# A change to a kernel

A Trainium2 kernel in raw Bass. Each change is traced through the code before it is run; then its result is given, and at the end why.

## The inputs

From the reference program:

~~~python
D_MODEL = 2048
BATCH = 1
SEQ = 256
DEPTH = 1
EPS = 1e-6
NSA_HEAD_DIM = 128
NSA_HEADS = D_MODEL // 256
NSA_KV_GROUPS = 2
NSA_HPG = NSA_HEADS // NSA_KV_GROUPS
NSA_WIDTH = NSA_HEADS * NSA_HEAD_DIM
NSA_KV_WIDTH = NSA_KV_GROUPS * NSA_HEAD_DIM
CMP_BLOCK = 32
CMP_STRIDE = 16
SLC_BLOCK = 64
SLC_TOPK = 16
WINDOW = 512
Q_BLOCK = 128
SEL_BIG = 1e6
RWKV_HEAD_DIM = 64
RWKV_HEADS = D_MODEL // 128
RWKV_WIDTH = RWKV_HEADS * RWKV_HEAD_DIM
W_RANK = 64
A_RANK = 64
G_RANK = 160
LNX_EPS = 64e-5
NSA_COLS = NSA_WIDTH + 6 * NSA_KV_WIDTH + 3 * NSA_HEADS
RWKV_COLS = 3 * RWKV_WIDTH + W_RANK + A_RANK + G_RANK
IN_COLS = NSA_COLS + RWKV_COLS
MIX_WIDTH = NSA_WIDTH + RWKV_WIDTH
MEM_TOKENS = 256
MEM_HEADS = 4
MEM_HEAD_DIM = D_MODEL // MEM_HEADS
N_GROUPS = 4
EXPERTS_PER_GROUP = 8
N_EXPERTS = N_GROUPS * EXPERTS_PER_GROUP
TOP_K_INNER = 2
EXPERT_FF = 256
kernel_name = "hymba_nsa_rwkv7_hiermoe_layer"
~~~

The reference program's inputs, by name, type and shape:

~~~text
x: float32 [1, 256, 2048]
mem: float32 [1, 256, 2048]
ln1_g: float32 [1, 2048]
w_in: float32 [1, 2048, 5944]
cmp_pos_k: float32 [1, 32, 128]
cmp_w1_k: float32 [1, 4096, 128]
cmp_w2_k: float32 [1, 128, 128]
cmp_pos_v: float32 [1, 32, 128]
cmp_w1_v: float32 [1, 4096, 128]
cmp_w2_v: float32 [1, 128, 128]
nsa_norm_g: float32 [1, 1024]
rwkv_mu: float32 [1, 3360]
rwkv_w0: float32 [1, 1024]
rwkv_w_up: float32 [1, 64, 1024]
rwkv_a0: float32 [1, 1024]
rwkv_a_up: float32 [1, 64, 1024]
rwkv_g_up: float32 [1, 160, 1024]
rwkv_k_k: float32 [1, 1024]
rwkv_k_a: float32 [1, 1024]
rwkv_r_k: float32 [1, 16, 64]
rwkv_lnx_g: float32 [1, 1024]
rwkv_lnx_b: float32 [1, 1024]
w_out: float32 [1, 2048, 2048]
ln_mem_g: float32 [1, 2048]
ln2_g: float32 [1, 2048]
wq_mem: float32 [1, 2048, 2048]
wk_mem: float32 [1, 2048, 2048]
wv_mem: float32 [1, 2048, 2048]
wo_mem: float32 [1, 2048, 2048]
ln3_g: float32 [1, 2048]
router_group_w: float32 [1, 2048, 4]
router_group_b: float32 [1, 4]
router_expert_w: float32 [1, 2048, 32]
router_expert_b: float32 [1, 32]
moe_w_gate: float32 [1, 32, 2048, 256]
moe_w_up: float32 [1, 32, 2048, 256]
moe_w_down: float32 [1, 32, 256, 2048]
lnf_g: float32 [2048]
~~~

## The kernel

This version passes the check below. Parts that the changes do not touch are left out, as marked.

~~~python
from contextlib import ExitStack
# ... lines 2 to 7 stand in the diff
AX = mybir.AxisListType
P = 128
T, D = 256, 2048
NT = T // P
NC = D // P
EPS = 1e-6
HD = 128
NH, NG = 8, 2
CMP, STRIDE = 32, 16
# ... lines 17 to 23 left out
RW = 1024
MH, MHD = 4, 512
NGR, EPG, NE, FF = 4, 8, 32, 256
CAP = 64
# ... lines 28 to 34 stand in the diff
        self.sem, self.steps, self.n = sem, list(steps), 0
        self.value = {k: i + 1 for i, k in enumerate(self.steps)}
        assert len(self.value) == len(self.steps)
    def at(self, key):
        return self.sem, self.value[key]
    def mark(self, key):
        assert self.steps[self.n] == key, (self.steps[self.n], key)
        self.n += 1
        return self.sem, 1
def decoder_layer(nc, x_in, mem, ln1_g, w_in, cmp_pos_k, cmp_w1_k, cmp_w2_k, cmp_pos_v, cmp_w1_v,
# ... lines 45 to 47 left out
                  router_expert_w, router_expert_b, moe_w_gate, moe_w_up, moe_w_down, lnf_g, out):
    ctx = ExitStack()
    with ctx:
        def sem(name):
# ... lines 52 to 57 stand in the diff
                self.at, self.end = start, end
            def take(self, *dims):
                n = 1
                for d in dims:
                    n *= d
                assert self.at + n <= self.end, (self.at, n, self.end)
                v = arena[:, self.at:self.at + n]
                self.at += n
                if len(dims) == 1:
                    return v
                names = "abcde"[:len(dims)]
                kw = {c: d for c, d in zip(names[1:], dims[1:])}
                return v.rearrange(f"p ({' '.join(names)}) -> p {' '.join(names)}", **kw)
# ... lines 71 to 77 stand in the diff
        prm = fixed.take(2 * P)
        prm2 = fixed.take(25)
        hm = fixed.take(4)
        rms_s = fixed.take(2)
        rms_r = fixed.take(2)
# ... lines 83 to 89 stand in the diff
        x_slot = ring[:, 0, :].rearrange("p (t d) -> p t d", t=NT)
        r1 = Region(start, ARENA)
        qT = r1.take(NH, T)
# ... lines 93 to 95 left out
        nsa_end = r1.at
# ... lines 97 to 126 left out
        keep2 = r2.at
# ... lines 128 to 142 left out
        mem_slot = ring[:, MEM_SLOT, :].rearrange("p (t d) -> p t d", t=NT)
        r3 = Region(keep2, ARENA)
        r3b = Region(start, ARENA)
# ... lines 146 to 170 stand in the diff
        rw = r5.take(NC, 36)
        rb = r5.take(36)
        lg = r5.take(2, 36)
        gd_, ge, geq, goh = (r5.take(2, NGR) for _ in range(4))
        rmax, rtop, pg, m2, e2, w1_, w2_ = (r5.take(2) for _ in range(7))
        d8, eq8, o1, o2, c8 = (r5.take(2, EPG) for _ in range(5))
        rtmp = r5.take(2, NE)
        routed, comb, posm = (r5.take(2, NE) for _ in range(3))
        wtie = r5.take(EPG)
        otmp = r5.take(4)
        otick = r5.take(8)
        cpair, kval = r5.take(NPAIR), r5.take(16)
        oflag, oinc, oslot, ones48, qval, pval = (r5.take(48) for _ in range(6))
        olist = r5.take(32)
# ... lines 185 to 192 stand in the diff
            0, 16, 32, 48, 56, 64, 72, 80, 88, 96, 104)
        c_mu, c_posk, c_posv = 128, 156, 188
        def col(i):
            return prm[:, i:i + 1]
        bank = [ctx.enter_context(nc.psum_tensor(f"bank{i}", [P, 512], F32)) for i in range(8)]
        def b2(i, n=2):
            return bank[i][:, :].rearrange("p (a b) -> p a b", a=n)
# ... lines 200 to 217 left out
        for g in range(NGRP):
            first = len(units)
# ... lines 220 to 238 left out
        index = {k: i for i, (k, _, _) in enumerate(units)}
        LOOPS = (("wout", w_out[0]), ("wq", wq_mem[0]), ("wo", wo_mem[0]))
        NLU = D // UC
# ... lines 242 to 248 stand in the diff
        s_up = sem("up_loaded")
        s_gl = [sem("wd_ad_loaded"), sem("gate_weights_loaded")]
        s_w2 = sem("w2_loaded")
        s_x = sem("x_loaded")
        s_late = sem("late_params_loaded")
# ... lines 254 to 263 left out
        order = {u: n for n, u in enumerate(proj)}
        last_in = [u for u in proj if u < index["w1k"]][-1]
        TOKMAJOR = {("vs", 0), ("vw", 0)} | {("mv", i) for i in range(8)}
        pe_proj = Progress(sem("pe_projected"), proj)
        act_proj = Progress(sem("act_projection_copied"), proj)
        pool_c = Progress(sem("pool_constants"), ["clear", "ident", "masks", "nsa", "moe"])
        pe_c = Progress(sem("pe_params"), ["prm"])
        dve_c = Progress(sem("dve_params"), ["prm", "mixm", "gds"])
        act_c = Progress(sem("act_params"), ["tm"])
        LV = range(1, 6)
        pe_rw = Progress(sem("pe_rwkv"), [
# ... lines 275 to 279 left out
        act_rw = Progress(sem("act_rwkv"), [
# ... lines 281 to 292 left out
        pool_rw = Progress(sem("pool_rwkv"), [
            k for g in range(NGRP) for k in
            [("X0", g, 0), ("X0", g, 1)] + [("AM", g, lv, tt) for lv in LV for tt in range(2)]])
        NORMS = ("n1", "nm", "na", "n2", "n3")
        fills = {k: (4 if k == "na" else 8) for k in NORMS}
        act_n = Progress(sem("act_norm"), [k for n in NORMS + ("nf",) for k in [(n, "sq"), (n, "sqrt")]])
        dve_n = Progress(sem("dve_norm"), [k for n in NORMS for k in
                                           [(n, "var"), (n, "xn")] + [(n, "out", f) for f in range(fills[n])]]
                         + [("nf", "var"), ("nf", "out")])
        pe_n = Progress(sem("pe_norm"), [(n, f) for n in NORMS for f in range(fills[n])])
        HT = [(h, tt) for h in range(NH) for tt in range(NT)]
        NHT = len(HT)
        pe_a = Progress(sem("pe_nsa"), ["h", "kv"] + [
# ... lines 306 to 308 left out
        dve_a = Progress(sem("dve_nsa"), ["cube", "gelu", "kcmp"] + [
            k for i in range(NHT + 1) for k in
            ([("m", i)] if i < NHT else []) + ([("p", i - 1)] if i > 0 else [])])
        act_a = Progress(sem("act_nsa"), ["hc", "th"] + [
# ... lines 313 to 315 left out
        pool_a = Progress(sem("pool_nsa"), ["blk"])
        pe_loop = sem("pe_loop")
        out_loop = sem("loop_copied")
        pe_m = Progress(sem("pe_mem"), [k for h in range(MH) for k in
                                        [("s", h, 0), ("s", h, 1), ("t", h), ("o", h)]])
        dve_m = Progress(sem("dve_mem"), [k for h in range(MH) for k in
                                          [("m", h, 0), ("m", h, 1), ("p", h, 0), ("p", h, 1)]])
# ... lines 323 to 337 stand in the diff
                return pe_n.at(("n1", 7))
            if key == "mem":
# ... lines 340 to 347 left out
        def flat(ap):
            return ap.rearrange("p a b -> p (a b)")
        block = ctx.enter_context(nc.Block())
        @block.sync
        def _(sp):
            def load(u):
                key, src, c0 = units[u]
# ... lines 355 to 359 left out
                dst = unit_kc(s)
                if key in ("x", "mem"):
                    src = (x_in if key == "x" else mem)[0].rearrange("(t p) d -> p t d", p=P)
                    dst = slot(s).rearrange("p (t d) -> p t d", t=NT)
                elif key in ("w1k", "w1v"):
                    w1 = (cmp_w1_k if key == "w1k" else cmp_w1_v)[0]
                    src = w1.rearrange("(l d) f -> d l f", d=HD)
                    dst = slot(s).rearrange("p (l f) -> p l f", l=CMP)
                elif key == "misc":
                    sp.dma_start(dst[:, :, P:2 * P], win[:, :, R0 + 3 * RW:R0 + 3 * RW + P]).then_inc(s_gl[0], 16)
                    src, dst = win[:, :, R0 + 3 * RW + P:R0 + 3 * RW + 2 * P], dst[:, :, 0:P]
                elif key == "misc2":
                    sp.dma_start(dst[:, :, 0:24], win[:, :, 2560:2584]).then_inc(s_gl[1], 16)
                    src, dst = win[:, :, R0 + 3 * RW + 256:R0 + 3 * RW + 288], dst[:, :, 32:64]
                else:
                    src = wcols(src, c0)
# ... lines 376 to 381 left out
            for w, r, n in rows:
                src = (rwkv_r_k[0].rearrange("(a b) d -> a (b d)", b=2) if w is None
# ... lines 384 to 419 left out
            for n, (_, w) in enumerate(LOOPS):
                wv_ = w.rearrange("(c p) n -> p c n", p=P)
                if n == 0:
                    for s in range(RING):
                        if units[loop_first - RING + s][0] != "pad":
                            sp.wait_ge(*freed(loop_first - RING + s))
                        sp.dma_start(unit_kc(s), wv_[:, :, s * UC:s * UC + UC]).then_inc(ring_full[s], 16)
                with sp.Fori(1 if n == 0 else 0, NLU // RING) as i:
                    for s in range(RING):
                        sp.wait_ge(pe_loop, n * NLU + s + 1 - RING + RING * i)
                        sp.dma_start(unit_kc(s), wv_[:, :, bass.ds((RING * i + s) * UC, UC)])\
# ... lines 431 to 470 stand in the diff
        @block.tensor
        def _(pe):
            def project(u, m):
                key = units[u][0]
                b, s, half, c = bank[order[u] % 2], u % RING, m // NC, m % NC
                if m == 0:
# ... lines 477 to 479 left out
                    if order[u] >= 2:
                        pe.wait_ge(*act_proj.at(proj[order[u] - 2]))
                    if key == ("mk", 0):
                        pe.wait_ge(*dve_n.at(("nm", "out", 7)))
# ... lines 484 to 796 left out
            pe.wait_ge(*dve_n.at(("n3", "out", 7)))
# ... lines 798 to 802 left out
            pe.wait_ge(*dve_r.at("routed"))
            pe.matmul(bank[3][:, 0:NE], strictU, routed[:, 0, 0:NE], start=True, stop=True)
            pe.matmul(bank[3][:, 64:64 + NE], ones, routed[:, 0, 0:NE], start=True, stop=False)
            pe.matmul(bank[3][:, 64:64 + NE], strictU, routed[:, 1, 0:NE], start=False, stop=True)\
              .then_inc(*pe_r.mark("pos"))
# ... lines 808 to 873 stand in the diff
            A = nc.scalar.activation
            def sumsq(name, src, n, junk):
                for tt in range(NT):
                    ins = A(junk, src[:, tt, 0:n], ACT.Square, accum_out=rms_s[:, tt:tt + 1])
                    if tt == 0:
                        act_self_(ins)
                ins.then_inc(*act_n.mark((name, "sq")))
                act.wait_ge(*dve_n.at((name, "var")))
                A(rms_s, rms_r, ACT.Sqrt).then_inc(*act_n.mark((name, "sqrt")))
            def copy_out(u):
# ... lines 884 to 897 left out
                else:
                    j = key[1]
                    if key[0] == "mv":
                        dst = vm[:, :, j * UC:j * UC + UC]
                    elif key[0] in ("vs", "vw"):
                        dst = vsw[:, ("vs", "vw").index(key[0])]
                    else:
                        into, at = {"q": (qT, 2 * j), "mk": (kmT, 2 * j), "kc": (kvc, 0), "vc": (kvc, 2),
                                    "ks": (ksw, 0), "kw": (ksw, 2)}[key[0]]
                        dst = into[:, at:at + 2, :]
# ... lines 908 to 912 left out
            first = list(range(1, fill_of[0][0]))
# ... lines 914 to 989 left out
            for i in range(NHT + 2):
# ... lines 991 to 1003 left out
                if 0 < i <= NHT:
# ... lines 1005 to 1011 left out
                    nc.scalar.copy(t_[0:NCMP, 4, :], bank[6][0:NCMP, 0:P]).then_inc(*act_a.mark(("t", i - 1)))
                    gap2(FILL2)
                if i > 1:
                    h, tt = HT[i - 2]
                    act.wait_ge(*pe_a.at(("o", i - 2)))
                    nc.scalar.copy(ya[:, tt, h * P:h * P + P], bank[7][:, 0:P]).then_inc(*act_a.mark(("o", i - 2)))
# ... lines 1018 to 1021 left out
            act.wait_ge(out_loop, 2 + NLU)
            sumsq("n2", x, D, flat(hT)[:, 0:D])
            with act.Fori(0, NLU // RING) as i:
                for s in range(RING):
                    act.wait_ge(pe_loop, NLU + s + 1 + RING * i)
                    nc.scalar.copy(qmT[:, bass.ds(2 * RING * i + 2 * s, 2), :], b2(s % 2)).then_inc(out_loop, 1)
            for h in range(MH):
# ... lines 1029 to 1035 left out
                nc.scalar.copy(flat(mpT[:, h % 2]), bank[4][:, :]).then_inc(*act_m.mark(("t", h)))
                act.wait_ge(*pe_m.at(("o", h)))
                for j in range(2):
                    ins = nc.scalar.copy(oT[:, 4 * h + 2 * j:4 * h + 2 * j + 2, :], b2(5 + j))
# ... lines 1040 to 1075 stand in the diff
                link(V.reciprocal(rms_r, rms_s))
                for tt in range(NT):
# ... lines 1078 to 1086 stand in the diff
                    tt, c4 = divmod(f, nf // 2)
                    dve.wait_ge(*pe_n.at((name, f)))
                    o = dst[:, 4 * c4:4 * c4 + 4, tt * P:tt * P + P]
# ... lines 1090 to 1094 left out
                    ins.then_inc(*dve_n.mark((name, "out", f)))
# ... lines 1096 to 1101 left out
            norm("n1", x_slot, x_slot, D).then_inc(*dve_n.mark(("n1", "xn")))
# ... lines 1103 to 1118 left out
            V.tensor_scalar(gds[:, 0, :], gds[:, 0, :], 0.5, 0.5, ALU.mult, ALU.add).then_inc(*dve_c.mark("gds"))
# ... lines 1120 to 1142 left out
                V.tensor_tensor(tA, tD, tA, ALU.subtract).then_inc(*dve_rw.mark(("D", g)))
# ... lines 1144 to 1274 left out
            norm("na", ya, ya, NH * HD).then_inc(*dve_n.mark(("na", "xn")))
            norm_out("na", concatT, c_nsa)
            def add_residual(n):
                with dve.Fori(0, NLU // RING) as i:
                    for s in range(RING):
                        dve.wait_ge(pe_loop, n * NLU + s + 1 + RING * i)
                        xs = x[:, :, bass.ds((RING * i + s) * UC, UC)]
                        V.tensor_tensor(xs, xs, b2(s % 2), ALU.add).then_inc(out_loop, 1)
            dve.wait_ge(s_x, 16)
            add_residual(0)
            norm("n2", x, xn, D).then_inc(*dve_n.mark(("n2", "xn")))
# ... lines 1286 to 1294 left out
                    link(V.reciprocal(mst[:, tt, 3:4], mst[:, tt, 2:3]))
                    V.tensor_scalar(mp[:, tt, :], mp[:, tt, :], mst[:, tt, 3:4], None, ALU.mult)\
                        .then_inc(*dve_m.mark(("p", h, tt)))
# ... lines 1298 to 1307 stand in the diff
                link(TT(dst, eq, bc(w.unsqueeze(1), 2, n), ALU.mult))
                link(V.tensor_reduce(rtop, dst, AX.X, ALU.max))
                link(TT(dst, dst, bc(rtop.unsqueeze(2), 2, n), ALU.is_equal))
# ... lines 1311 to 1313 left out
            TT(gd_, lg[:, :, 0:NGR], bc(rmax.unsqueeze(2), 2, NGR), ALU.subtract).then_inc(*dve_r.mark("gd"))
            dve.wait_ge(*act_r.at("ge"))
# ... lines 1316 to 1328 left out
            V.tensor_reduce(m2, d8, AX.X, ALU.max).then_inc(*dve_r.mark("m2"))
            dve.wait_ge(*act_r.at("e2"))
            link(TT(eq8, d8, bc(m2.unsqueeze(2), 2, EPG), ALU.is_equal))
            first_only(o2, eq8, wtie)
            link(V.tensor_scalar(w1_, e2, 1.0, None, ALU.add))
# ... lines 1334 to 1339 stand in the diff
            link(TT(o1, o1, o2, ALU.add))
            for t in range(NT):
# ... lines 1342 to 1345 left out
            ins.then_inc(*dve_r.mark("routed"))
# ... lines 1347 to 1350 left out
            V.tensor_copy(otmp[:, 0:2], posm[:, 0, 0:2]).then_inc(*dve_r.mark("posm"))
            dve.wait_ge(*pe_r.at("cnt"))
            r1_ = slice(0, 1)
            V.tensor_reduce(cpair[r1_], bank[2][r1_, 128:128 + NE].rearrange("p (q e) -> p q e", e=2), AX.X, ALU.max)\
                .then_inc(*dve_r.mark("most"))
            dve.wait_ge(*dve_r.at("most"))
# ... lines 1357 to 1365 left out
            for j, v in enumerate((qval, pval)):
                t3 = otab2.rearrange("p (k j) -> p k j", j=48)[r1_]
                link(TT(t3, o3, bc(v[r1_].unsqueeze(1), 16, 48), ALU.mult))
# ... lines 1369 to 1398 stand in the diff
            G_ = nc.gpsimd
            def select(ap, op, base, pattern, ch, fill=0.0):
# ... lines 1401 to 1403 left out
            G_.memset(tB[:, 0, 0:P], 0.0).then_inc(*pool_c.mark("clear"))
            link(G_.memset(ident, 0.0))
            link(select(ident, ALU.not_equal, 0, [[-1, P]], 1, fill=1.0))
            G_.memset(zraw, 0.0).then_inc(*pool_c.mark("ident"))
# ... lines 1408 to 1465 left out
            G_.tensor_copy(biasw[:, 0, 0:1], biasw[:, 0, 0:1]).then_inc(*pool_c.mark("nsa"))
# ... lines 1467 to 1483 left out
            select(strictU, ALU.is_gt, 0, [[1, P]], -1).then_inc(*pool_c.mark("moe"))
            pool.wait_ge(*dve_r.at("posm"))
            def carry(k):
                G_.tensor_tensor(otick[:, k:k + 1], ones[:, 0:1], ones[:, 0:1], ALU.mult)
            def columns(q, p=None):
                G_.tensor_copy(ccol, comb[:, :, bass.ds(2 * q, 2)])
                G_.tensor_copy(pcol, posm[:, :, bass.ds(2 * q, 2)])
                G_.tensor_copy(pfp, gpass[:, 0:1] if p is None else gpass[:, bass.ds(p, 1)]).then_inc(pool_mc, 1)
            def gather_onehots(n):
                pool.wait_ge(pool_mc, 2 * n + 1)
                G_.tensor_tensor(pcol, pcol, bc(pfp.unsqueeze(2), 2, 2), ALU.subtract).then_inc(pool_mc, 1)
                pool.wait_ge(pool_mc, 2 * n + 2)
                carry(0)
                for tt in range(NT):
                    for e in range(2):
                        ins = G_.tensor_scalar(G[:, tt, e * CAP:e * CAP + CAP], iota_r, pcol[:, tt, e:e + 1], None,
# ... lines 1500 to 1506 stand in the diff
                        ins = G_.tensor_scalar(Gw[:, tt, e * CAP:e * CAP + CAP], iota_r, pcol[:, tt, e:e + 1],
                                               ccol[:, tt, e:e + 1], ALU.is_equal, ALU.mult)
                ins.then_inc(pool_gw, 1)
            def after_scatter(n):
                pool.wait_ge(pool_gw, n + 1)
# ... lines 1512 to 1542 stand in the diff
        "wv_mem", "wo_mem", "ln3_g", "router_group_w", "router_group_b", "router_expert_w", "router_expert_b",
        "moe_w_gate", "moe_w_up", "moe_w_down", "lnf_g"]
# ... lines 1545 to 1556 left out
    for i, (shape, dtype) in enumerate(_OUTS):
# ... lines 1558 to 1563 left out
~~~

## The check

Each version is built for the chip and then run in the instruction-level simulator with its race detector on. The run must end, and the outputs must be finite and agree with the reference within bounds. A version can fail by a data race, a semaphore race, a deadlock, NaN or inf, wrong values, a read of memory that it has not written, or a refusal by the build. The simulator fills memory that was never written with NaN and refuses most reads of bytes that still belong to an earlier tile.

## Change 1, to the kernel above

~~~diff
--- before.py
+++ after.py
@@ -2,6 +2,7 @@
 import concourse.bass as bass
 from concourse import mybir
 F32 = mybir.dt.float32
+F32R = mybir.dt.float32r
 I32 = mybir.dt.int32
 ALU = mybir.AluOpType
 ACT = mybir.ActivationFunctionType
@@ -28,7 +29,11 @@
 NPAIR = NE // 2
 UC = 256
 RING = 4
-MRING = 6
+MRAW = 3
+SPLITS = 3
+MU, MH2 = 6, 12
+GUH = 8
+DSHARE = 1536
 BIG = -1e30
 class Progress:
     def __init__(self, sem, steps):
@@ -52,6 +57,9 @@
             return ctx.enter_context(nc.semaphore(name))
         ARENA = 52992
         arena = ctx.enter_context(nc.sbuf_tensor("arena", [P, ARENA], F32))
+        arena_base = nc.sbuf_base - 4 * ARENA
+        def over(name, at, *dims, dtype=F32R):
+            return nc.alloc_sbuf_tensor_at(name, [P, *dims], dtype, offset=arena_base + 4 * at)
         small_i = ctx.enter_context(nc.sbuf_tensor("small_i", [P, 128], I32))
         class Region:
             def __init__(self, start, end):
@@ -71,7 +79,9 @@
         UN = NC * UC
         fixed = Region(0, ARENA)
         ring = fixed.take(RING, UN)
+        hT_at = fixed.at
         hT = fixed.take(NC, T)
+        concat_at = fixed.at
         concatT = fixed.take(NC, T)
         ident = fixed.take(P)
         bd64 = fixed.take(P)
@@ -83,7 +93,7 @@
         gates = fixed.take(2, 24)
         maskc = fixed.take(2, 16)
         biasc = fixed.take(2, 16)
-        start = fixed.at
+        start = -(-fixed.at // 8) * 8
         MEM_SLOT = 3
         def flat4(ap, n):
             return ap.rearrange("p c t -> p (c t)")[:, 0:n].rearrange("p (n m) -> p n m", n=4)
@@ -146,25 +156,42 @@
         xn = r3b.take(NT, D)
         assert r3b.at <= nsa_end
         x = r3.take(NT, D)
+        x_end = r3.at
         mp = r3.take(2, T)
         mpT = r3.take(2, 2, T)
         mst = r3.take(2, 8)
         oT = concatT
         qmT = xn.rearrange("p t d -> p (t d)").rearrange("p (c t) -> p c t", t=T)
-        r4 = Region(nsa_end, keep2)
-        xslots = r4.take(2, UN)
+        HU = UN // 2
+        WS = 3 * CAP
+        spl = [over(f"split{i}", at, 2, HU) for i, at in
+               enumerate((MRAW * UN, nsa_end, nsa_end + UN))]
+        assert nsa_end + 2 * UN <= keep2
+        raw = over("weights_raw", 0, MRAW, UN, dtype=F32)
+        h3_raw = over("h3_raw", start, NT, D, dtype=F32)
+        h3 = (over("h3_hi", concat_at, NT, D), over("h3_lo", start, NT, D))
+        r6 = Region(x_end, ARENA)
+        hs = (over("gathered_hi", hT_at, NC, WS), over("gathered_lo", r6.at, NC, WS))
+        r6.take(NC * WS)
+        osp = (over("down_hi_lo_0", hT_at + NC * WS, 2, 512), over("down_hi_lo_1", r6.at, 2, 512))
+        r6.take(2 * 512)
         r5 = Region(r3.at, ARENA)
         lnb = r5.take(D)
-        hsel = hT[:, :, 0:P]
+        r5.at = max(r5.at, r6.at)
         hid = r5.take(FF)
         thm = r5.take(FF)
-        tT = r5.take(4, P)
-        G = r5.take(2, P)
+        tTs = (over("hidden_hi", r5.at, 2, WS), over("hidden_lo", r5.at + 2 * WS, 2, WS))
+        r5.take(4 * WS)
+        Gt = over("scatter_onehots", r5.at, NT, P)
+        r5.take(NT * P)
+        G = over("gather_onehots", r5.at, NT, P)
+        r5.take(NT * P)
         Gw = r5.take(2, P)
+        wcol = r5.take(1)
+        lnf = ring[:, 0, 0:D]
         pcol, ccol = r5.take(2, 2), r5.take(2, 2)
         pfp = r5.take(1)
         gpass = r5.take(4)
-        osel = flat4(concatT, D)
         iota_r = r5.take(CAP)
         strictU = r5.take(P)
         ones = r5.take(P)
@@ -185,8 +212,7 @@
         otab, otab2 = r5.take(768), r5.take(768)
         ioti = small_i[:, 64:128]
         def slot(s):
-            u = ring[:, s, :] if s < RING else xslots[:, s - RING, :]
-            return u
+            return ring[:, s, :]
         def unit_kc(s):
             return slot(s).rearrange("p (c n) -> p c n", n=UC)
         c_ln1, c_lnm, c_ln2, c_nsa, c_w0, c_a0, c_kk, c_ka, c_rk, c_lg, c_lb = (
@@ -242,7 +268,8 @@
         n_before = loop_first + NLU * len(LOOPS)
         assert index["mem"] % RING == MEM_SLOT
         assert n_before % RING == 0 and NLU % RING == 0
-        ring_full = [sem(f"ring_full{s}") for s in range(MRING)]
+        ring_full = [sem(f"ring_full{s}") for s in range(RING)]
+        moe_full = [sem(f"moe_raw_full{s}") for s in range(MRAW)]
         def full(u):
             return ring_full[u % RING], 16 * (u // RING + 1)
         s_prm = sem("params_loaded")
@@ -323,15 +350,17 @@
         act_m = Progress(sem("act_mem"), [k for h in range(MH) for k in
                                           [("e", h, 0), ("e", h, 1), ("t", h), ("o", h)]])
         pe_r = Progress(sem("pe_router"), ["logits", "pos", "cnt"])
-        dve_r = Progress(sem("dve_router"), ["gd", "m2", "routed", "posm", "most", "ovi"])
-        act_r = Progress(sem("act_router"), ["ge", "e2"])
-        pe_hs, act_hs = sem("moe_gathered"), sem("moe_gather_copied")
-        pe_gu, act_th, dve_hid = sem("moe_gate_up"), sem("moe_tanh"), sem("moe_hidden")
-        pe_tr, dve_tT = sem("moe_transposed"), sem("moe_transposed_copied")
-        pe_dn, act_os = sem("moe_down"), sem("moe_down_copied")
+        dve_r = Progress(sem("dve_router"), ["h3lo", "gd", "m2", "routed", "posm", "most", "ovi"])
+        act_r = Progress(sem("act_router"), ["h3hi", "ge", "e2"])
+        act_hi, dve_lo, pool_lo = sem("moe_weights_hi"), sem("moe_weights_lo_dve"), sem("moe_weights_lo_pool")
+        pe_hu = sem("moe_half_units_read")
+        pe_hs, act_hs, dve_hs = sem("moe_gathered"), sem("moe_gathered_hi"), sem("moe_gathered_lo")
+        act_th, dve_h1, dve_hid = sem("moe_tanh"), sem("moe_hidden_1"), sem("moe_hidden")
+        pe_trg, dve_gt = sem("moe_onehots_transposed"), sem("moe_onehots_copied")
+        pe_trh, act_tT, dve_tT = sem("moe_hidden_transposed"), sem("moe_hidden_hi"), sem("moe_hidden_lo")
+        act_os, dve_os = sem("moe_down_hi"), sem("moe_down_lo")
         pe_sc, dve_sc = sem("moe_scattered"), sem("moe_added")
-        pool_g, pool_gw = sem("moe_gather_onehot"), sem("moe_scatter_onehot")
-        dve_h1, pool_mc = sem("moe_hidden_1"), sem("moe_columns")
+        pool_g, pool_gw, pool_mc = sem("moe_gather_onehot"), sem("moe_scatter_onehot"), sem("moe_columns")
         def freed(u):
             key = units[u][0]
             if key == "x":
@@ -431,40 +460,41 @@
                           .then_inc(ring_full[s], 16)
             sp.wait_ge(*pe_m.at(("o", MH - 1)))
             sp.dma_start(lnb, ln3_g[0].partition_broadcast(P)).then_inc(s_late, 16)
-            sp.dma_start(rw[:, :, 0:NGR], router_group_w[0].rearrange("(c p) n -> p c n", p=P)).then_inc(s_late, 16)
-            sp.dma_start(rw[:, :, NGR:], router_expert_w[0].rearrange("(c p) n -> p c n", p=P)).then_inc(s_late, 16)
+            sp.dma_start(rw[:, :, 0:NGR], router_group_w[0].rearrange("(p c) n -> p c n", p=P)).then_inc(s_late, 16)
+            sp.dma_start(rw[:, :, NGR:], router_expert_w[0].rearrange("(p c) n -> p c n", p=P)).then_inc(s_late, 16)
             sp.dma_start(rb[:, 0:NGR], router_group_b[0].partition_broadcast(P)).then_inc(s_late, 16)
             sp.dma_start(rb[:, NGR:], router_expert_b[0].partition_broadcast(P)).then_inc(s_late, 16)
-            def moe_load(pair, s):
-                if s < RING:
-                    w = (moe_w_gate, moe_w_up)[s % 2][0, bass.ds(2 * pair + s // 2, 1)]
-                    sp.dma_start(unit_kc(s), w.rearrange("e (c p) n -> p (e c) n", p=P)).then_inc(ring_full[s], 16)
+            def moe_load(pair, j):
+                w = (moe_w_gate, moe_w_up, moe_w_down)[j // 2][0, bass.ds(2 * pair + j % 2, 1)]
+                s = j % MRAW
+                if j < 4:
+                    sp.dma_start(raw[:, s, :].rearrange("p (c n) -> p c n", n=FF), w.rearrange("e (p c) n -> p (e c) n", p=P)).then_inc(moe_full[s], 16)
                 else:
-                    w = moe_w_down[0, bass.ds(2 * pair + s - RING, 1)]
-                    sp.dma_start(slot(s).rearrange("p (c n) -> p c n", n=D),
-                                 w.rearrange("e (c p) n -> p (e c) n", p=P)).then_inc(ring_full[s], 16)
-            def moe_slot_free(n, s):
-                if s < RING:
-                    sp.wait_ge(pe_gu, 4 * n + s - 3)
+                    sp.dma_start(raw[:, s, :].rearrange("p (c n) -> p c n", n=D),
+                                 w.rearrange("e (c p) n -> p (e c) n", p=P)).then_inc(moe_full[s], 16)
+            def moe_slot_free(n, j):
+                sp.wait_ge(dve_lo, MH2 * n + 2 * (j - MRAW) + 2)
+                sp.wait_ge(pool_lo, MH2 * n + 2 * (j - MRAW) + 2)
+            for j in range(MU):
+                if j < MRAW:
+                    sp.wait_ge(pe_loop, NLU * len(LOOPS) - RING + 1 + j)
                 else:
-                    sp.wait_ge(pe_dn, 4 * n)
-            for s in range(MRING):
-                if s < RING:
-                    sp.wait_ge(pe_loop, NLU * len(LOOPS) - RING + 1 + s)
-                moe_load(0, s)
+                    moe_slot_free(0, j)
+                moe_load(0, j)
             with sp.Fori(1, NPAIR) as i:
-                for s in range(MRING):
-                    moe_slot_free(i, s)
-                    moe_load(i, s)
+                for j in range(MU):
+                    moe_slot_free(i, j)
+                    moe_load(i, j)
             sp.wait_ge(*dve_r.at("ovi"))
             nov = sp.value_load(small_i[0:1, 0:1], min_val=0, max_val=14)
             with sp.If(nov > 0):
                 with sp.Fori(0, nov) as k:
                     q = sp.value_load(small_i[0:1, bass.ds(k + 16, 1)], min_val=0, max_val=NPAIR - 1)
-                    for s in range(MRING):
-                        moe_slot_free(k + NPAIR, s)
-                        moe_load(q, s)
-            sp.dma_start(lnb, lnf_g.partition_broadcast(P)).then_inc(s_late, 16)
+                    for j in range(MU):
+                        moe_slot_free(k + NPAIR, j)
+                        moe_load(q, j)
+            moe_slot_free(nov + NPAIR, MRAW - 1)
+            sp.dma_start(lnf, lnf_g.partition_broadcast(P)).then_inc(s_late, 16)
             sp.wait_ge(*dve_n.at(("nf", "out")))
             sp.dma_start(out[0].rearrange("(t p) d -> p t d", p=P), x).then_inc(s_out, 16)
             sp.wait_ge(s_out, 16)
@@ -808,66 +838,85 @@
             for tt in range(NT):
                 mm = pe.matmul(bank[2][:, 128:128 + NE], ones, routed[:, tt, 0:NE], start=tt == 0, stop=tt == 1)
             mm.then_inc(*pe_r.mark("cnt"))
-            def gather(n, bank_free):
-                pe.wait_ge(pool_g, n + 1)
-                for f in range(4):
-                    if f >= 2:
-                        pe.wait_ge(act_hs, 4 * n + f - 1)
-                    elif bank_free:
-                        pe.wait_ge(dve_sc, 8 * n - 7 + f)
-                    for j in range(4):
-                        for tt in range(NT):
-                            c = 4 * f + j
-                            mm = pe.matmul(bank[1 + f % 2][:, j * P:j * P + P], xn[:, tt, c * P:c * P + P],
-                                           G[:, tt, :], start=tt == 0, stop=tt == 1)
-                    mm.then_inc(pe_hs, 1)
-            def visit(n):
-                pe.wait_ge(act_hs, 4 * n + 4)
-                for s in range(RING):
-                    e, j = divmod(s, 2)
-                    pe.wait_ge(ring_full[s], 16 * (n_before // RING + 1) + 16 * n)
-                    for c in range(NC):
-                        mm = pe.matmul(bank[0][64 * e:64 * e + 64, j * FF:j * FF + FF],
-                                       hsel[:, c, 64 * e:64 * e + 64], unit_kc(s)[:, c, :],
-                                       start=c == 0, stop=c == NC - 1)
-                    mm.then_inc(pe_gu, 1)
-                gather(n + 1, True)
-                pe.wait_ge(dve_hid, n + 1)
+            def gather_fill(n, f, scattered):
+                if f >= 2:
+                    pe.wait_ge(dve_hs, 4 * n + f - 1)
+                elif scattered:
+                    pe.wait_ge(dve_sc, 8 * n - 9 + f)
+                for j in range(4):
+                    c = 4 * f + j
+                    for tt in range(NT):
+                        for part in range(2):
+                            mm = pe.matmul(bank[1 + f % 2][:, j * P:j * P + P], h3[part][:, tt, c * P:c * P + P],
+                                           G[:, tt, :], start=tt + part == 0, stop=tt + part == 2)
+                mm.then_inc(pe_hs, 1)
+            def scatter_fill(m, f):
+                q, tt = divmod(f, 2)
+                if tt == 0:
+                    pe.wait_ge(dve_os, 4 * m + q + 1)
+                if f < 2:
+                    pe.wait_ge(dve_hs, 4 * m + 7 + f)
+                else:
+                    pe.wait_ge(dve_sc, 8 * m + f - 1)
+                for part in range(2):
+                    mm = pe.matmul(bank[1 + f % 2][:, :], Gt[:, tt, :], osp[q % 2][:, part, :],
+                                   start=part == 0, stop=part == 1)
+                mm.then_inc(pe_sc, 1)
+            def split_ready(n, h):
+                pe.wait_ge(dve_lo, MH2 * n + h + 1)
+                pe.wait_ge(pool_lo, MH2 * n + h + 1)
+            PASSES = ((0, 0), (0, 1), (1, 0))
+            def visit(n, first=False):
+                pe.wait_ge(dve_hs, 4 * n + 4)
+                for h in range(GUH):
+                    j, e, hf = h // 4, h // 2 % 2, h % 2
+                    split_ready(n, h)
+                    for c in range(NC // 2):
+                        w = spl[h % SPLITS][:, :, c * FF:c * FF + FF]
+                        for k, (a, b) in enumerate(PASSES):
+                            mm = pe.matmul(bank[0][:, j * FF:j * FF + FF],
+                                           hs[a][:, NC // 2 * hf + c, e * CAP:e * CAP + P], w[:, b, :],
+                                           start=e + hf + c + k == 0, stop=e == hf == 1 and c == NC // 2 - 1 and k == 2)
+                    mm.then_inc(pe_hu, 1)
+                    if not first:
+                        scatter_fill(n - 1, h)
                 pe.wait_ge(pool_gw, n + 1)
-                for j in range(2):
-                    pe.transpose(bank[3][:, j * P:j * P + P], hid[:, j * P:j * P + P], ident)
                 for tt in range(NT):
                     mm = pe.transpose(bank[3][:, (2 + tt) * P:(3 + tt) * P], Gw[:, tt, :], ident)
-                mm.then_inc(pe_tr, 1)
+                mm.then_inc(pe_trg, 1)
+                pe.wait_ge(pool_g, n + 2)
+                for f in range(3):
+                    gather_fill(n + 1, f, not first)
+                pe.wait_ge(dve_hid, n + 1)
+                for j in range(2):
+                    mm = pe.transpose(bank[3][:, j * P:j * P + P], hid[:, j * P:j * P + P], ident)
+                mm.then_inc(pe_trh, 1)
+                gather_fill(n + 1, 3, not first)
                 pe.wait_ge(dve_tT, n + 1)
-                for e in range(2):
-                    pe.wait_ge(ring_full[RING + e], 16 * n + 16)
-                for q in range(4):
-                    for e in range(2):
-                        wd = slot(RING + e).rearrange("p (c n) -> p c n", n=D)
-                        for f in range(2):
-                            mm = pe.matmul(bank[4 + q][64 * e:64 * e + 64, :], tT[:, f, 64 * e:64 * e + 64],
-                                           wd[:, f, q * 512:q * 512 + 512], start=f == 0, stop=f == 1)
-                    mm.then_inc(pe_dn, 1)
-                for f in range(8):
-                    q, tt = divmod(f, 2)
-                    if tt == 0:
-                        pe.wait_ge(act_os, 4 * n + q + 1)
-                    if f < 2:
-                        pe.wait_ge(act_hs, 4 * n + 7 + f)
-                    else:
-                        pe.wait_ge(dve_sc, 8 * n + f + 1)
-                    pe.matmul(bank[1 + f % 2][:, :], tT[:, 2 + tt, :], osel[:, q, :], start=True, stop=True)\
-                      .then_inc(pe_sc, 1)
+                for h in range(GUH, MH2):
+                    e, f = divmod(h - GUH, 2)
+                    split_ready(n, h)
+                    for q in range(4):
+                        w = spl[h % SPLITS][:, :, q * 512:q * 512 + 512]
+                        for k, (a, b) in enumerate(PASSES):
+                            mm = pe.matmul(bank[4 + q][:, :], tTs[a][:, f, e * CAP:e * CAP + P], w[:, b, :],
+                                           start=e + f + k == 0, stop=e + f + k == 4)
+                    mm.then_inc(pe_hu, 1)
             pe.wait_ge(*dve_r.at("most"))
-            gather(0, False)
-            with pe.Fori(0, NPAIR) as i:
+            pe.wait_ge(*dve_r.at("h3lo"))
+            pe.wait_ge(pool_g, 1)
+            for f in range(4):
+                gather_fill(0, f, False)
+            visit(0, first=True)
+            with pe.Fori(1, NPAIR) as i:
                 visit(i)
             pe.wait_ge(*dve_r.at("ovi"))
             nov = pe.value_load(small_i[0:1, 0:1], min_val=0, max_val=14)
             with pe.If(nov > 0):
                 with pe.Fori(0, nov) as k:
                     visit(k + NPAIR)
+            for f in range(8):
+                scatter_fill(nov + NPAIR - 1, f)
         @block.scalar
         def _(act):
             act_self_ = Chain(act, act_self)
@@ -1040,36 +1089,72 @@
                 ins.then_inc(*act_m.mark(("o", h)))
             act.wait_ge(out_loop, 2 + 3 * NLU)
             sumsq("n3", x, D, flat(hT)[:, 0:D])
+            act.wait_ge(*dve_n.at(("n3", "xn")))
+            nc.scalar.copy(h3[0][:, :, :], h3_raw[:, :, :]).then_inc(*act_r.mark("h3hi"))
             act.wait_ge(*dve_r.at("gd"))
             A(ge, gd_, ACT.Exp).then_inc(*act_r.mark("ge"))
             act.wait_ge(*dve_r.at("m2"))
             A(e2, m2, ACT.Exp).then_inc(*act_r.mark("e2"))
-            def gather_copies(n):
-                for f in range(4):
-                    act.wait_ge(pe_hs, 4 * n + f + 1)
-                    nc.scalar.copy(hsel[:, 4 * f:4 * f + 4, :], b2(1 + f % 2, 4)).then_inc(act_hs, 1)
-            def visit(n):
-                act.wait_ge(pe_gu, 4 * n + 4)
+            def gathered(n, f):
+                act.wait_ge(pe_hs, 4 * n + f + 1)
+                for e in range(2):
+                    ins = nc.scalar.copy(hs[0][:, 4 * f:4 * f + 4, e * P:e * P + CAP],
+                                         b2(1 + f % 2, 4)[:, :, e * CAP:e * CAP + CAP])
+                ins.then_inc(act_hs, 1)
+            def weights(n, h, first):
+                j, hf = divmod(h, 2)
+                if hf == 0:
+                    act.wait_ge(moe_full[j % MRAW], 16 * (j // MRAW + 1) + 32 * n)
+                if not first or h >= SPLITS:
+                    act.wait_ge(pe_hu, MH2 * n + h + 1 - SPLITS)
+                nc.scalar.copy(spl[h % SPLITS][:, 0, :], raw[:, j % MRAW, hf * HU:hf * HU + HU]).then_inc(act_hi, 1)
+            def down(m, q):
+                if q < 2:
+                    act.wait_ge(pe_hu, MH2 * m + MH2)
+                else:
+                    act.wait_ge(pe_sc, 8 * m + 2 * q - 2)
+                nc.scalar.copy(osp[q % 2][:, 0, :], bank[4 + q][:, :]).then_inc(act_os, 1)
+            def visit(n, first=False):
+                weights(n, 0, first)
+                weights(n, 1, first)
+                if not first:
+                    down(n - 1, 0)
+                    down(n - 1, 1)
+                for h in range(2, 10):
+                    weights(n, h, first)
+                    if not first and h in (4, 6):
+                        down(n - 1, h // 2)
+                act.wait_ge(pe_hu, MH2 * n + GUH)
                 A(thm, bank[0][:, 0:FF], ACT.Tanh, scale=0.5).then_inc(act_th, 1)
-                gather_copies(n + 1)
-                for q in range(4):
-                    act.wait_ge(pe_dn, 4 * n + q + 1)
-                    nc.scalar.copy(osel[:, q, :], bank[4 + q][:, :]).then_inc(act_os, 1)
-            gather_copies(0)
-            with act.Fori(0, NPAIR) as i:
+                for f in range(3):
+                    gathered(n + 1, f)
+                act.wait_ge(pe_trh, n + 1)
+                for e in range(2):
+                    ins = nc.scalar.copy(tTs[0][:, :, e * P:e * P + CAP],
+                                         b2(3, 4)[:, 0:2, e * CAP:e * CAP + CAP])
+                ins.then_inc(act_tT, 1)
+                gathered(n + 1, 3)
+                weights(n, 10, first)
+                weights(n, 11, first)
+            for f in range(4):
+                gathered(0, f)
+            visit(0, first=True)
+            with act.Fori(1, NPAIR) as i:
                 visit(i)
             act.wait_ge(*dve_r.at("ovi"))
             nov = act.value_load(small_i[0:1, 0:1], min_val=0, max_val=14)
             with act.If(nov > 0):
                 with act.Fori(0, nov) as k:
                     visit(k + NPAIR)
-            act.wait_ge(dve_sc, 2 + 8 * NPAIR + 8 * nov)
-            sumsq("nf", x, D, flat(concatT)[:, D:2 * D])
+            for q in range(4):
+                down(nov + NPAIR - 1, q)
+            act.wait_ge(dve_sc, 8 * NPAIR + 8 * nov)
+            sumsq("nf", x, D, slot(1)[:, 0:D])
         @block.vector
         def _(dve):
             link = Chain(dve, dve_self)
             V = nc.vector
-            def norm(name, src, dst, n, gain=None):
+            def norm(name, src, dst, n, gain=None, order=lambda ap: ap):
                 dve.wait_ge(*act_n.at((name, "sq")))
                 V.tensor_scalar(rms_r, rms_s, 1.0 / n, EPS, ALU.mult, ALU.add).then_inc(*dve_n.mark((name, "var")))
                 dve.wait_ge(*act_n.at((name, "sqrt")))
@@ -1078,9 +1163,14 @@
                     if gain is None:
                         ins = V.tensor_scalar(dst[:, tt, 0:n], src[:, tt, 0:n], rms_r[:, tt:tt + 1], None, ALU.mult)
                     else:
-                        ins = V.scalar_tensor_tensor(out=dst[:, tt, 0:n], in0=src[:, tt, 0:n],
-                                                     scalar=rms_r[:, tt:tt + 1], in1=gain, op0=ALU.mult, op1=ALU.mult)
+                        o = dst[:, tt, 0:n]
+                        if order is by_partition:
+                            o = o.rearrange("q (c p) -> q c p", p=P)
+                        ins = V.scalar_tensor_tensor(out=o, in0=order(src[:, tt, 0:n]), scalar=rms_r[:, tt:tt + 1],
+                                                     in1=order(gain), op0=ALU.mult, op1=ALU.mult)
                 return ins
+            def by_partition(ap):
+                return ap.rearrange("q (p c) -> q c p", c=NC)
             def norm_out(name, dst, gcol):
                 nf = fills[name]
                 for f in range(nf):
@@ -1298,10 +1388,15 @@
             dve.wait_ge(out_loop, 2 + NLU)
             add_residual(2)
             dve.wait_ge(s_late, 80)
-            norm("n3", x, xn, D, gain=lnb).then_inc(*dve_n.mark(("n3", "xn")))
+            norm("n3", x, xn, D, gain=lnb, order=by_partition).then_inc(*dve_n.mark(("n3", "xn")))
             norm_out("n3", hT, None)
+            dve.wait_ge(*act_r.at("h3hi"))
+            V.tensor_tensor(h3[1][:, :, :], h3_raw[:, :, :], h3[0][:, :, :].bitcast(F32), ALU.subtract).then_inc(*dve_r.mark("h3lo"))
             dve.wait_ge(*pool_c.at("moe"))
             dve.wait_ge(*pe_r.at("logits"))
+            for part in range(2):
+                V.memset(hs[part][:, :, CAP:P].bitcast(I32), 0)
+                V.memset(tTs[part][:, :, CAP:P].bitcast(I32), 0)
             TT = V.tensor_tensor
             def first_only(dst, eq, w):
                 n = w.shape[-1]
@@ -1334,6 +1429,8 @@
             link(V.reciprocal(w1_, w1_))
             link(TT(w1_, w1_, pg, ALU.mult))
             link(TT(w2_, w1_, e2, ALU.mult))
+            link(V.tensor_scalar(w1_, w1_, 0.5, None, ALU.mult))
+            link(V.tensor_scalar(w2_, w2_, 0.5, None, ALU.mult))
             link(TT(c8, o1, bc(w1_.unsqueeze(2), 2, EPG), ALU.mult))
             link(TT(eq8, o2, bc(w2_.unsqueeze(2), 2, EPG), ALU.mult))
             link(TT(c8, c8, eq8, ALU.add))
@@ -1369,30 +1466,82 @@
                 link(V.tensor_reduce(olist[r1_, 16 * j:16 * j + 16], t3, AX.X, ALU.add))
             V.tensor_copy(small_i[r1_, 16:48], olist[r1_, 0:32])
             V.tensor_copy(small_i[r1_, 0:1], oinc[r1_, 47:48]).then_inc(*dve_r.mark("ovi"))
-            def visit(n):
+            def weights(n, h):
+                r = raw[:, h // 2 % MRAW, h % 2 * HU:h % 2 * HU + DSHARE]
+                sp_ = spl[h % SPLITS]
+                dve.wait_ge(act_hi, MH2 * n + h + 1)
+                V.tensor_tensor(sp_[:, 1, 0:DSHARE], r, sp_[:, 0, 0:DSHARE].bitcast(F32), ALU.subtract)\
+                    .then_inc(dve_lo, 1)
+            def down(m, q):
+                dve.wait_ge(act_os, 4 * m + q + 1)
+                o = osp[q % 2]
+                V.tensor_tensor(o[:, 1, :], bank[4 + q][:, :], o[:, 0, :].bitcast(F32), ALU.subtract).then_inc(dve_os, 1)
+            def add(m, f):
+                q, tt = divmod(f, 2)
+                dve.wait_ge(pe_sc, 8 * m + f + 1)
+                xs = x[:, tt, q * 512:q * 512 + 512]
+                V.tensor_tensor(xs, xs, bank[1 + f % 2][:, :], ALU.add).then_inc(dve_sc, 1)
+            def gathered(n, f):
+                dve.wait_ge(act_hs, 4 * n + f + 1)
+                for e in range(2):
+                    cols = (slice(None), slice(4 * f, 4 * f + 4), slice(e * P, e * P + CAP))
+                    ins = V.tensor_tensor(hs[1][cols], b2(1 + f % 2, 4)[:, :, e * CAP:e * CAP + CAP],
+                                          hs[0][cols].bitcast(F32), ALU.subtract)
+                ins.then_inc(dve_hs, 1)
+            def visit(n, first=False):
+                weights(n, 0)
+                weights(n, 1)
+                if not first:
+                    down(n - 1, 0)
+                    down(n - 1, 1)
+                weights(n, 2)
+                for h in range(3, 10):
+                    if not first:
+                        add(n - 1, h - 3)
+                    weights(n, h)
+                    if not first and h in (4, 6):
+                        down(n - 1, h // 2)
+                if not first:
+                    add(n - 1, 7)
+                dve.wait_ge(pe_trg, n + 2)
+                V.tensor_reduce(wcol, bank[3][:, 2 * P:4 * P], AX.X, ALU.add)
+                V.tensor_scalar(Gt[:, :, :].rearrange("p a b -> p (a b)"), bank[3][:, 2 * P:4 * P], 0.0, None,
+                                ALU.is_gt).then_inc(dve_gt, 1)
                 dve.wait_ge(act_th, n + 1)
                 V.scalar_tensor_tensor(out=hid, in0=thm, scalar=1.0, in1=bank[0][:, 0:FF], op0=ALU.add, op1=ALU.mult)\
                     .then_inc(dve_h1, 1)
                 dve.wait_ge(dve_h1, n + 1)
-                V.scalar_tensor_tensor(out=hid, in0=hid, scalar=0.5, in1=bank[0][:, FF:2 * FF], op0=ALU.mult,
+                V.scalar_tensor_tensor(out=hid, in0=hid, scalar=wcol, in1=bank[0][:, FF:2 * FF], op0=ALU.mult,
                                        op1=ALU.mult).then_inc(dve_hid, 1)
-                dve.wait_ge(pe_tr, n + 2)
-                V.tensor_copy(flat(tT), bank[3][:, :]).then_inc(dve_tT, 1)
-                dve.wait_ge(dve_sc, 8 * n + 2)
-                for f in range(8):
-                    q, tt = divmod(f, 2)
-                    dve.wait_ge(pe_sc, 8 * n + f + 1)
-                    xs = x[:, tt, q * 512:q * 512 + 512]
-                    V.tensor_tensor(xs, xs, bank[1 + f % 2][:, :], ALU.add).then_inc(dve_sc, 1)
-            V.tensor_copy(otmp[:, 2:4], posm[:, 0, 0:2]).then_inc(dve_sc, 2)
-            with dve.Fori(0, NPAIR) as i:
+                for f in range(3):
+                    gathered(n + 1, f)
+                dve.wait_ge(act_tT, n + 1)
+                for e in range(2):
+                    cols = (slice(None), slice(None), slice(e * P, e * P + CAP))
+                    ins = V.tensor_tensor(tTs[1][cols], b2(3, 4)[:, 0:2, e * CAP:e * CAP + CAP],
+                                          tTs[0][cols].bitcast(F32), ALU.subtract)
+                ins.then_inc(dve_tT, 1)
+                gathered(n + 1, 3)
+                weights(n, 10)
+                weights(n, 11)
+            for f in range(4):
+                gathered(0, f)
+            visit(0, first=True)
+            with dve.Fori(1, NPAIR) as i:
                 visit(i)
             nov = dve.value_load(small_i[0:1, 0:1], min_val=0, max_val=14)
             with dve.If(nov > 0):
                 with dve.Fori(0, nov) as k:
                     visit(k + NPAIR)
+            last = nov + NPAIR - 1
+            down(last, 0)
+            down(last, 1)
+            for f in range(8):
+                add(last, f)
+                if f in (1, 3):
+                    down(last, 2 + f // 2)
             dve.wait_ge(s_late, 96)
-            norm("nf", x, x, D, gain=lnb).then_inc(*dve_n.mark(("nf", "out")))
+            norm("nf", x, x, D, gain=lnf).then_inc(*dve_n.mark(("nf", "out")))
         @block.gpsimd
         def _(pool):
             link = Chain(pool, pool_self)
@@ -1500,7 +1649,7 @@
                                                ALU.is_equal)
                 ins.then_inc(pool_g, 1)
             def scatter_onehots(n):
-                pool.wait_ge(pe_tr, n + 1)
+                pool.wait_ge(pe_trg, n + 1)
                 carry(1)
                 for tt in range(NT):
                     for e in range(2):
@@ -1512,31 +1661,44 @@
                 carry(2)
                 pool.wait_ge(pe_hs, 4 * n + 4)
                 carry(3)
+            def weights(n, h):
+                r = raw[:, h // 2 % MRAW, h % 2 * HU + DSHARE:h % 2 * HU + HU]
+                sp_ = spl[h % SPLITS]
+                pool.wait_ge(act_hi, MH2 * n + h + 1)
+                G_.tensor_tensor(sp_[:, 1, DSHARE:HU], r, sp_[:, 0, DSHARE:HU].bitcast(F32), ALU.subtract)\
+                    .then_inc(pool_lo, 1)
             columns(0)
             gather_onehots(0)
             pool.wait_ge(pool_g, 1)
-            G_.tensor_copy(otick[:, 7:8], ones[:, 0:1]).then_inc(pe_tr, 1)
+            G_.tensor_copy(otick[:, 7:8], ones[:, 0:1]).then_inc(pe_trg, 1)
             with pool.Fori(0, NPAIR - 1) as i:
+                for h in range(3):
+                    weights(i, h)
                 scatter_onehots(i)
                 after_scatter(i)
                 columns(i + 1)
                 gather_onehots(i + 1)
+                for h in range(3, MH2):
+                    weights(i, h)
             pool.wait_ge(*dve_r.at("ovi"))
             nov = pool.value_load(small_i[0:1, 0:1], min_val=0, max_val=14)
             def listed(k):
                 q = pool.value_load(small_i[0:1, bass.ds(k + 16, 1)], min_val=0, max_val=NPAIR - 1)
                 p_ = pool.value_load(small_i[0:1, bass.ds(k + 32, 1)], min_val=0, max_val=3)
                 columns(q, p_)
-            scatter_onehots(NPAIR - 1)
-            after_scatter(NPAIR - 1)
-            listed(0)
-            gather_onehots(NPAIR)
+            def visit_listed(n, k):
+                for h in range(3):
+                    weights(n, h)
+                scatter_onehots(n)
+                after_scatter(n)
+                listed(k)
+                gather_onehots(n + 1)
+                for h in range(3, MH2):
+                    weights(n, h)
+            visit_listed(NPAIR - 1, 0)
             with pool.If(nov > 0):
                 with pool.Fori(0, nov) as k:
-                    scatter_onehots(k + NPAIR)
-                    after_scatter(k + NPAIR)
-                    listed(k + 1)
-                    gather_onehots(k + NPAIR + 1)
+                    visit_listed(k + NPAIR, k + 1)
 _INS = ["x", "mem", "ln1_g", "w_in", "cmp_pos_k", "cmp_w1_k", "cmp_w2_k", "cmp_pos_v", "cmp_w1_v", "cmp_w2_v",
         "nsa_norm_g", "rwkv_mu", "rwkv_w0", "rwkv_w_up", "rwkv_a0", "rwkv_a_up", "rwkv_g_up", "rwkv_k_k",
         "rwkv_k_a", "rwkv_r_k", "rwkv_lnx_g", "rwkv_lnx_b", "w_out", "ln_mem_g", "ln2_g", "wq_mem", "wk_mem",
~~~

### Trace

1. Hunks in order.
   - F32R, MRAW=3, SPLITS=3, MU=6, MH2=12, GUH=8 and DSHARE=1536 come in.
   - `over` makes float32r aliases of arena offsets, and `start` is rounded to 8 words.
   - xslots, hsel, tT and osel go. `spl`, `raw`, `h3`, `hs`, `osp`, `tTs`, `Gt`, `wcol` and `lnf` come in, and `G` is redefined.
   - `moe_full` replaces the six-slot ring count, and the semaphore list is rewritten.
   - SP loads router and gate/up weights as `(p c)`, and six raw units per visit pass through three slots.
   - PE, ACT, DVE and Pool visits are rewritten. The scatter moves into the next visit, with a tail after the loop.
   - Norm n3 permutes columns, and the routing weights are halved.

2. Space and overlap. The ring is words 0..16383, hT starts at 16384 and concatT at 20480. `raw` is slots 0..2 and split 0 is slot 3 (12288..16383). `hs[0]` takes 3072 words of hT and `osp[0]` the last 1024, exactly 4096. `h3[0]` is concatT; `h3[1]` and `h3_raw` are xn at `start`. `hs[1]` and `osp[1]` cover x_end..x_end+4096, which overlaps lnb (x_end+1552..+3600). `r5.at = max(...)` moves later buffers past it. r5 grows by 496+256+256+1 = 1009 words. keep2 is set in left-out lines, so the total cannot be formed.

3. Are overlapped bytes dead? lnb is last read in the n3 norm on DVE. `hs[1]` is first written by DVE memset later, behind the wait on `logits`. `hs[0]` over hT is cleared behind that same wait, after PE has read hT. ACT writes concatT after `out_loop >= 2+3*NLU`, when PE's last loop has been consumed. The same wait frees slot 3 and the split region before ACT writes them. Closed.

4. Permutation. xn position c*128+p receives feature p*16+c, because `"q (p c) -> q c p"` has c=16. Transposed chunk c therefore has feature p*16+c on partition p. Router, gate and up rows `"(p c) n -> p c n"` give the same feature. Down keeps `(c p)`, matching hidden feature f*128+p. The final norm uses the default order. Closed.

5. h3 split. ACT reads `h3_raw` after `("n3","xn")`. DVE overwrites it in place after `h3hi`. Do PE's n3 transposes still read xn? `norm_out` waits `pe_n` fill 7 before DVE reaches the subtraction. PE gathers after `h3lo`. Closed.

6. Raw slots. First loads wait pe_loop 21, 22, 23. Unit 3 waits dve_lo and pool_lo >= 2, the two halves of unit 0. Visit 1 unit 0 waits 12-6+2 = 8, through unit 3, which held slot 0. Unit 2 waits 12. ACT's high read is covered, since both low subtractions wait `act_hi`. `moe_full` targets for visit 0 are 16,16,16,32,32,32, plus 32 per visit, and each slot has one load in flight, which meets the Trainium skill's DMA warning on shared semaphores. Closed.

7. Split slots. ACT at h=3, n=0 waits pe_hu >= 1. At n=1, h=0 it waits 10, meaning half 9 (slot 0) was read. 12 is a multiple of 3, so slots line up. Pool writes low columns 1536..2047 and DVE 0..1535; PE waits both. Closed.

8. Matmul arithmetic. For e=0 the stationary columns are 0..127: data 0..63 and zeros 64..127. For e=1 they are 64..191: zeros, then data. Accumulating both on 128 partitions leaves expert e at partitions 64e. Gate starts at e+hf+c+k==0 and ends at h=3; up starts at h=4. Does up's start spoil gate? The Trainium skill's PSUM page says `first_mm` clears bits of the bank, not data, and gate's group is finished. Down stops at e+f+k=4, the unique last pass. The gather's stop at tt+part==2 is also unique.

9. First visit. Gather fills 0..3 need dve_hs 1 and 2 for fills 2 and 3. Pool does halves 0..2, then passes pe_trg >= 1 by its own initial increment and pe_hs >= 4, and continues with half 3. PE transposes Gw, making pe_trg 2, and fills 0..2 of visit 1. DVE's order is weights 9, pe_trg 2, act_th 1, hid, gathered 0..2. PE fill 2 needs dve_hs 5, which needs only fill 0. `pe_trh` then feeds ACT, DVE's `dve_tT` and halves 8..11. ACT issued halves 8 and 9 before tanh (pe_hu 6, 7), and 10 and 11 need pe_hu 8 and 9. No cycle.

10. Middle visit n, m=n-1, checked for a cycle. DVE does add 0 before weights 3. Add 0 needs scatter fill 0, which follows h=0 and dve_os 4m+1, and both downs precede weights 2. ACT's down 2 needs pe_sc 8m+2, after h=1. PE fill 4 needs dve_os 4m+3 and add 2. DVE has down 2 at h=4 and add 2 at h=5, needing only fill 2. Fill 6 needs dve_os 4m+4 (down 3 at h=6) and add 4 at h=7. Fill 7 needs add 5, before weights 8. ACT's half 8 needs pe_hu 12n+6, already reached at h=5. No cycle.

11. Banks. Scatter fill 0 waits dve_hs 4m+7 and fill 1 waits 4m+8, the last gathers in banks 1 and 2. Later fills wait 8m+f-1, so add f-2 is done. Gather into visit 2 waits dve_sc 7 and 8, adds 6 and 7 of visit 0. Banks 4..7 are rewritten at h=8 after fill 6 waited dve_os 4m+4. Bank 3: `dve_hid` follows the reads of the Gw half, ACT reads before DVE through `act_tT`, and PE waits `dve_tT`. Bank 0: DVE reads after `act_th`, and PE waits `dve_hid`. No pair of engines meets.

12. Buffer reuse. `osp[q%2]` for q=2 waits pe_sc 8m+2, fills 0 and 1; for q=3, 8m+4. `Gt` is rewritten after add 7, hence after fill 7. Is it ready unwaited by `dve_gt`? `dve_os` comes from a later DVE subtraction. `hs` is overwritten after pe_hs of the next gather, behind all eight half-units. `wcol` is written before the `dve_h1` producer and read after `dve_h1 >= n+1`, so the stale-scalar hazard of the VectorE page is met.

13. Values. `wcol` sums a slot's weight over both token tiles and holds w/2. (tanh(g/2)+1)·g·up·w/2 is the weighted SiLU product. `Gt` is the one-hot, because routed weights are positive. Weight products use three passes, dropping only low×low.

14. Tail. The last visit still gathers once more, and Pool supplies it in `visit_listed`. ACT down 2 waits 8m+2. DVE runs down 2 after add 1 and down 3 after add 3, as fills 4 and 6 need. dve_sc totals 8·(NPAIR+nov). `lnf` in slot 0 waits for all 12·(nov+NPAIR) low halves. The slot 1 junk write follows the final adds. s_late reaches 96.

15. Operands. Pool touches only SBUF; each DVE subtraction has at most one PSUM input; PSUM is written only by PE. The zero pads of `hs` and `tTs` are written before `most`. Whether the builder accepts I32-written zeros under a float32r reader, or the `over` offsets, is not something the Trainium skill says.

16. No fault found. The riskiest access is the deferred scatter into banks 1 and 2 amid gathers, closed by `pe.wait_ge(dve_hs, 4 * m + 7 + f)` and `pe.wait_ge(dve_sc, 8 * n - 9 + f)`. Remaining doubt is arena space and float32r build rules. The forecast is a pass.

Verdict before the run: it passes the check (chance of passing: 77 in 100).

### Result

The version read memory that it had not written, or went out of bounds.

~~~text
RuntimeError: Attempt to read data for sbuf tensor h3_raw_53 (id: 12) accessed memory that's potentially conflicting with
  - arena (line 59, 
~~~

## Trying a fix

The message refuses a read of `h3_raw` because the bytes may conflict with `arena`; it is cut after "line 59,". The n3 norm writes its result through `xn`, a view of `arena` whose 4096 words begin at `start`. The change lays the separate tensor `h3_raw` over those words, but no instruction writes through it. ACT waits for `("n3","xn")` and copies from `h3_raw`, so the order is right but the bytes still belong to `arena`. The line that sets it off is `h3_raw = over("h3_raw", start, NT, D, dtype=F32)`; its second reader is the DVE subtraction. Both reads have to go through the tensor that wrote the bytes, and `xn` has the same shape and dtype. The other printed aliases are written through their own tensors before being read, so only these two readers need mending.

~~~diff
--- before.py
+++ after.py
@@ -169,5 +169,4 @@
         assert nsa_end + 2 * UN <= keep2
         raw = over("weights_raw", 0, MRAW, UN, dtype=F32)
-        h3_raw = over("h3_raw", start, NT, D, dtype=F32)
         h3 = (over("h3_hi", concat_at, NT, D), over("h3_lo", start, NT, D))
         r6 = Region(x_end, ARENA)
@@ -1091,5 +1090,5 @@
             sumsq("n3", x, D, flat(hT)[:, 0:D])
             act.wait_ge(*dve_n.at(("n3", "xn")))
-            nc.scalar.copy(h3[0][:, :, :], h3_raw[:, :, :]).then_inc(*act_r.mark("h3hi"))
+            nc.scalar.copy(h3[0][:, :, :], xn[:, :, :]).then_inc(*act_r.mark("h3hi"))
             act.wait_ge(*dve_r.at("gd"))
             A(ge, gd_, ACT.Exp).then_inc(*act_r.mark("ge"))
@@ -1392,5 +1391,5 @@
             norm_out("n3", hT, None)
             dve.wait_ge(*act_r.at("h3hi"))
-            V.tensor_tensor(h3[1][:, :, :], h3_raw[:, :, :], h3[0][:, :, :].bitcast(F32), ALU.subtract).then_inc(*dve_r.mark("h3lo"))
+            V.tensor_tensor(h3[1][:, :, :], xn[:, :, :], h3[0][:, :, :].bitcast(F32), ALU.subtract).then_inc(*dve_r.mark("h3lo"))
             dve.wait_ge(*pool_c.at("moe"))
             dve.wait_ge(*pe_r.at("logits"))
~~~

Both reads now use the view that the n3 norm wrote, and `h3_raw` is gone, so its conflict cannot recur. No count, semaphore or arena offset moves. The subtraction still overwrites its first input at the same addresses, now from `xn` into `h3_lo`. The main risk is that nothing after the first read was shown to run: the split arithmetic, the many other aliases and the deferred scatter may hide a second fault. A pass is still likelier. Chance of passing: 73 in 100.

The patched version was refused by the build.

~~~text
DOES NOT COMPILE: (TensorTensor: I-7928)Source Kernel "kernel:"File "kernel.py",line 1393 [INTERNAL_ERROR] [NCC_IBIR228] State buffer allocation failed: total size of tensors that need to be allocated in state buffer to execute I-7928 exceeds state buffer per-partition capacity.
Total accessed bytes per partition: 244744
Tensor details:
arena: 211968 Bytes per Partition and total of: 27131904 Bytes in SB
h3_hi_53: 16384 Bytes per Partition and total of: 2097152 Bytes in SB
h3_lo_54: 16384 Bytes per Partition and total of: 2097152 Bytes in SB
SB partition size: 229376
[cut]
~~~

### A second try, on top of the first

The refused read was not reached again: the first patch fell short, because it broke a build limit of its own. Line 1393 is now the DVE subtraction, which names `arena`, `h3_hi` and `h3_lo`. Their sizes, 211968 + 16384 + 16384, make 244736 bytes; the message counts 244744, above the 229376 of a partition. The verifier counts overlapping tensors in full, and `xn` had brought `arena` in. An instruction on `arena` has room for one 16384-byte alias, which is why the ACT copy fits. The repair can keep the owned read and split the subtraction: first `xn` minus `h3_hi` into `xn`, then `xn` into `h3_lo`, with `link` ordering the two.

~~~diff
--- before.py
+++ after.py
@@ -1391,5 +1391,6 @@
             norm_out("n3", hT, None)
             dve.wait_ge(*act_r.at("h3hi"))
-            V.tensor_tensor(h3[1][:, :, :], xn[:, :, :], h3[0][:, :, :].bitcast(F32), ALU.subtract).then_inc(*dve_r.mark("h3lo"))
+            link(V.tensor_tensor(xn[:, :, :], xn[:, :, :], h3[0][:, :, :].bitcast(F32), ALU.subtract))
+            V.tensor_scalar(h3[1][:, :, :], xn[:, :, :], 1.0, None, ALU.mult).then_inc(*dve_r.mark("h3lo"))
             dve.wait_ge(*pool_c.at("moe"))
             dve.wait_ge(*pe_r.at("logits"))
~~~

Each of the two DVE instructions touches `arena` and one alias, 228352 bytes and some 8 more, under 229376. ACT has read `xn` before `h3hi`, and `norm_out` has waited for the last PE fill, so overwriting `xn` is safe. The second instruction writes exactly the addresses it reads and rounds only the low part. The `link` step adds one to DVE's own chain. The untested remainder, with its aliases and deferred scatter, is the larger risk. Chance of passing: 72 in 100.

The patched version passed the check.

The run confirms both parts: the ownership refusal is gone and the two-instruction subtraction fits the build. The patched version was not run on a chip. By the printed lines the bytes read and the difference stored stay the same, so the patch quiets the check and cures no data fault. It gives up the single subtraction for an extra DVE instruction and one ordered step, and the bytes of `xn` end as the low part, as they would have in the failing version. That `link` makes the second instruction wait for the first rests on `Chain`, whose definition is left out. No other reader needed mending for this check.

## Why change 1 failed

The deciding rule is the check's own: bytes belong to the tensor that wrote them, and most reads through another name, those through `h3_raw` among them, are refused, whatever the waits. Before the change the printed reads of this normalized data go through `xn`, the view of `arena` it was written under.

The second refusal came from the first patch. The build adds up the full size of every tensor an instruction names, overlapping or not. Keeping the alias out of the large allocation's name had met that limit; reading `xn` gave it up, and the split met it again.

The bytes, addresses and waits served a chip in the failing version too: `xn` is finished before ACT reads it, and DVE overwrites it only after `h3hi`. The printed code gives a chip nothing to go wrong at this read, so only the checker objects.

The trace in hindsight. Step 5 went wrong. It says "ACT reads `h3_raw` after `("n3","xn")`" and closes on timing alone. It assumed that equal addresses make the two names interchangeable. Step 2 had already noted that `h3[1]` and `h3_raw` are `xn` at `start`, and the check's text gives the rule. Searching the new names for their writers would have settled it: `h3_raw` appears once as a definition and twice as a source, never as a destination.

Step 15 came near with its doubt about the `over` offsets, but framed it as a build question and never asked who writes each alias. Step 16's "No fault found" is false for this check. It placed the main risk in banks 1 and 2, which the patched version leaves as they were and which passed.

The first try's forecast weighed the arena offsets but not the tensors each instruction names. Adding their sizes for the three-operand subtraction would have shown the refusal before the run.

The slot, half-unit and semaphore counts in steps 6, 7, 9, 10 and 11 recount correctly, as does the growth of 1009 words in step 2.

To carry over. When a change lays a new tensor name over existing SBUF bytes, list for each read the name through which its bytes were last written. In this simulator most reads through another tensor's name are refused, however well the wait orders the bytes. When swapping one name for another, also add up the full sizes of the tensors that each instruction then names.
